# A change to a kernel

A Trainium2 kernel in raw Bass. Each change is traced through the code before it is run; then its result is given, and at the end why.

## The inputs

From the reference program:

~~~python
D_MODEL = 1024
BATCH = 1
SEQ = 512
DEPTH = 2
A_HEADS = 6
A_KDIM = 128
A_VDIM = 64
A_CHUNK = 64
B_HEADS = 6
B_HDIM = 64
B_BLOCK = 128
C_GROUPS = ((128, 1), (512, 4), (2048, 16))
C_HEADS_PER_GROUP = 4
C_HEADS = C_HEADS_PER_GROUP * len(C_GROUPS)
C_HDIM = 64
C_BLOCK = 128
D_FF = 2816
N_BRANCH = 3
N_NORMS = 6
EPS = 1e-6
NEG_BIG = -1e30
TINY = 1e-30
A_QK = A_HEADS * A_KDIM
A_V = A_HEADS * A_VDIM
B_W = B_HEADS * B_HDIM
C_W = C_HEADS * C_HDIM
C_OUT = C_HEADS_PER_GROUP * C_HDIM
IN_COLS = 2 * A_QK + 2 * A_V + 3 * B_W + 3 * C_W + N_BRANCH * D_MODEL
kernel_name = 'hybrid_hgrn2_stickbreak_dilated_macaron'
_drawn_inputs = setup_inputs
def setup_inputs(seed: int = 0) -> dict:
    key = jax.random.key(seed)
    ks = jax.random.split(key, 18)
    nrm = jax.random.normal
    f32 = jnp.float32
    return {
        'x': nrm(ks[0], (BATCH, SEQ, D_MODEL), f32),
        'c': nrm(ks[1], (BATCH, D_MODEL), f32),
        'w_ada': nrm(ks[2], (DEPTH, D_MODEL, 9 * D_MODEL), f32) * (0.5 * D_MODEL ** -0.5),
        'b_ada': nrm(ks[3], (DEPTH, 9 * D_MODEL), f32) * 0.01,
        'norm_g': 1.0 + 0.05 * nrm(ks[4], (DEPTH, N_NORMS, D_MODEL), f32),
        'ffn1_w_in': nrm(ks[5], (DEPTH, D_MODEL, 2 * D_FF), f32) * D_MODEL ** -0.5,
        'ffn1_w_out': nrm(ks[6], (DEPTH, D_FF, D_MODEL), f32) * D_FF ** -0.5,
        'w_in': nrm(ks[7], (DEPTH, D_MODEL, IN_COLS), f32) * D_MODEL ** -0.5,
        'hgrn_lb_logits': nrm(ks[8], (DEPTH, A_QK), f32),
        'hgrn_norm_g': 1.0 + 0.05 * nrm(ks[9], (DEPTH, A_VDIM), f32),
        'w_branch_a': nrm(ks[10], (DEPTH, A_V, D_MODEL), f32) * A_V ** -0.5,
        'w_branch_b': nrm(ks[11], (DEPTH, B_W, D_MODEL), f32) * B_W ** -0.5,
        'w_branch_c': nrm(ks[12], (DEPTH, C_OUT, D_MODEL), f32) * C_OUT ** -0.5,
        'w_out': nrm(ks[13], (DEPTH, D_MODEL, D_MODEL), f32) * D_MODEL ** -0.5,
        'ffn2_w_in': nrm(ks[14], (DEPTH, D_MODEL, 2 * D_FF), f32) * D_MODEL ** -0.5,
        'ffn2_w_out': nrm(ks[15], (DEPTH, D_FF, D_MODEL), f32) * D_FF ** -0.5,
    }
def setup_inputs(seed=0):
    import zlib
    import numpy as np
    out = dict(_drawn_inputs(seed))
    spreads = {}
    factors = {'b_ada': 2.873, 'hgrn_lb_logits': 4.549, 'hgrn_norm_g': 4.134}
    for name, (base, spread) in spreads.items():
        noise = np.random.default_rng([zlib.crc32(name.encode()), seed]).standard_normal(out[name].shape)
        drawn = base * np.exp(spread * noise) if base else spread * noise
        out[name] = jnp.asarray(drawn.astype(out[name].dtype))
    for name, factor in factors.items():
        out[name] = (out[name] * factor).astype(out[name].dtype)
    return out
~~~

## The kernel

This version passes the check below. Parts that the changes do not touch are left out, as marked.

~~~python
import math
from contextlib import ExitStack
import numpy as np
import concourse.bass as bass
from concourse import mybir
F32 = mybir.dt.float32
F32R = mybir.dt.float32r
U8 = mybir.dt.uint8
ALU = mybir.AluOpType
ACT = mybir.ActivationFunctionType
AX = mybir.AxisListType
P = 128
D = 1024
SEQ = 512
DEPTH = 2
KT = D // P
TT = SEQ // P
DFF = 2816
FT = DFF // P
# ... lines 20 to 28 left out
FI, FO = FT, FT // 2
# ... lines 30 to 64 left out
PREPARE_AT, HEAD_AT = {}, {}
# ... lines 66 to 72 left out
G_MIX = G_FO1 + FO
# ... lines 74 to 77 left out
NG = G_FO2 + FO
# ... lines 79 to 83 left out
TILE0 = [0]
# ... lines 85 to 87 left out
TURN_OF = {}
# ... lines 89 to 93 left out
ROW_ENDS = (G_MIX, G_FFN2, NG)
HALVED = tuple(g for e in ROW_ENDS for g in (e - 2, e - 1))
# ... lines 96 to 104 left out
ADA_ALL = 9 * D // SEQ
ADA_CHUNKS = (FI // 2, ADA_ALL - FI // 2)
ADA_FIRST = 5
ADA_OWN = ADA_ALL - ADA_FIRST - ADA_CHUNKS[0]
ADA_BEFORE = (0, ADA_CHUNKS[0])
def chunks(l, f):
    return ADA_OWN if f and l == DEPTH - 1 else ADA_CHUNKS[f]
# ... lines 112 to 130 left out
        at, n = CONST[name]
# ... lines 132 to 158 left out
def body(nc, ctx, t, out):
    slopes = alibi_slopes(C_HEADS)
    base = (nc.sbuf_base + 31) // 32 * 32
    at = [base]
# ... lines 163 to 173 left out
    WH = [sb(f"WH{i}", [P, 2048], F32R) for i in range(2)]
    WL = [sb(f"WL{i}", [P, 2048], F32R) for i in range(2)]
# ... lines 176 to 180 left out
    MOD = sb("MOD", [P, 72])
# ... lines 182 to 193 left out
    ident, ones = const("ident"), const("ones")
    GH = sb("GH", [P, FT, SEQ], F32R, phase)
    GL = sb("GL", [P, FT, SEQ], F32R, phase + FT * 2048)
    at[0] = phase + 2 * FT * 2048
    SB = [sb(f"SB{i}", [P, SEQ]) for i in range(2)]
    AW = [sb(f"AW{i}", [P, SEQ]) for i in range(2)]
    AACC = [sb("AACC0", [P, SEQ])]
# ... lines 201 to 212 left out
    WXH = [sb(f"WXH{i}", [P, 2048], F32R, phase + 45056 + 16384 * i) for i in range(2)]
    WXL = [sb(f"WXL{i}", [P, 2048], F32R, phase + 53248 + 16384 * i) for i in range(2)]
# ... lines 215 to 271 left out
    PS = ctx.enter_context(nc.psum_tensor("PS", [P, 8, 512], F32))
    XD = nc.dram_tensor("x_kept", (P, KT, SEQ), F32, kind="Internal").ap()
    per_layer, now = {}, [0]
    def sig(name, count=0):
        sem = ctx.enter_context(nc.semaphore(name))
        per_layer[sem.num] = count
        return sem
    def at(sem, n):
        return now[0] * per_layer[sem.num] + n
    const_in, c_rows_in, x_in = sig("const_in"), sig("c_rows_in"), sig("x_in")
    c_turned, c_out_of_psum, c_act, lb_exp = sig("c_turned"), sig("c_out_of_psum"), sig("c_act"), sig("lb_exp")
    lb_step, lb_part, eps_set, mask_set = sig("lb_step"), sig("lb_part"), sig("eps_set"), sig("mask_set")
    x_turned, x_out = sig("x_turned"), sig("x_out")
    rowl_in, cols_turned, cols_out = sig("rowl_in"), sig("cols_turned"), sig("cols_out")
    first_in, first_part, first_pair, first_sum, first_out = (
        [sig(f"first_in{i}") for i in range(3)], sig("first_part"), sig("first_pair"), sig("first_sum"), sig("first_out"))
    first_loaded, first_high = [sig(f"first_loaded{i}") for i in range(2)], sig("first_high")
    res_turned, res_out, stored = sig("res_turned"), [sig(f"res_out{i}") for i in range(2)], sig("stored")
    loaded = [sig(f"loaded{i}", 16 * LOADS[i]) for i in range(2)]
    w_high, w_low, w_used = sig("w_high", NG), sig("w_low", NG), sig("w_used", used_count(NG - 1))
    part_high = sig("part_high", 3 * (NM - 3))
    ngr_in, lb_out = sig("ngr_in", 16), sig("lb_out", 1)
# ... lines 294 to 300 stand in the diff
    n2_mm, n2_ln, n2_r = (sig(n) for n in ("n2_mm", "n2_ln", "n2_r"))
    u_done, h_high, h_low = (sig(n) for n in ("u_done", "h_high", "h_low"))
    a_done, silu_done, gated, g_high, g_low = (sig(n, 2 * FT) for n in ("a_done", "silu_done", "gated", "g_high", "g_low"))
    tile_done = sig("tile_done", NTILES - NM)
    tile_out = [sig(f"tile_out{i}", (NTILES + 1 - i) // 2) for i in range(2)]
    vt_turned, vt_out = sig("vt_turned", NTURNS), sig("vt_out", NTURNS)
    x_kept, x_back = sig("x_kept", 16), sig("x_back", 16)
    p_abs, p_e, p_ln, p_ls, p_t, p_sg, p_sn, p_q, p_k = (
        sig(n, A_HEADS) for n in ("p_abs", "p_e", "p_ln", "p_ls", "p_t", "p_sg", "p_sn", "p_q", "p_k"))
    p_f, p_lf, p_log, p_mask = sig("p_f", 3 * A_HEADS), sig("p_lf", 2 * A_HEADS), sig("p_log", 3 * A_HEADS), sig("p_mask", A_HEADS)
    NL = A_HEADS * A_LEVELS
    v_diff, v_decay, v_scaled, v_mm, v_out = (sig(n, NL) for n in ("v_diff", "v_decay", "v_scaled", "v_mm", "v_out"))
    i_diag, i_s0, i_diff, i_decay, i_kd, i_eb, i_qb, i_turn, i_kdt, i_u, i_o, i_oout = (
        sig(n, A_HEADS) for n in ("i_diag", "i_s0", "i_diff", "i_decay", "i_kd", "i_eb", "i_qb", "i_turn", "i_kdt",
                                  "i_u", "i_o", "i_oout"))
    i_st, kl_set, i_qk = sig("i_st", 3 * A_HEADS), sig("kl_set", 2), sig("i_qk", A_HEADS)
    gn_silu, an, an_ln, an_r = sig("gn_silu", 1), sig("an", 5), sig("an_ln", 1), sig("an_r", 1)
    b_z, b_abs, b_e, b_ln, b_sp, b_spm, b_arg, b_a, b_pv, b_out = (
        sig(n, B_HEADS) for n in ("b_z", "b_abs", "b_e", "b_ln", "b_sp", "b_spm", "b_arg", "b_a", "b_pv", "b_out"))
    units = [(h, i) for h in range(C_HEADS) for i in ((0, 2) if h < C_SLOTS else (0,))]
    NU = len(units)
    c_s, c_bias, c_max, c_sub, c_p, c_t, c_pt, c_pv, c_out = (
        sig(n, NU) for n in ("c_s", "c_bias", "c_max", "c_sub", "c_p", "c_t", "c_pt", "c_pv", "c_out"))
    c_ones, c_perm, cmb, cmb_e = sig("c_ones", 1), sig("c_perm", 16 * 16), sig("cmb", 10), sig("cmb_e", 1)
    cmb_x = sig("cmb_x", 1)
    yt_done, yt_high, yt_low = sig("yt_done", KT), sig("yt_high", KT), sig("yt_low", KT)
    g_sig = sig("g_sig", 24)
    br_done, br_mul, br_add, m_high, m_low, br_sum = (
        sig("br_done", KT // 2), sig("br_mul", KT), sig("br_add", KT), sig("m_high", KT), sig("m_low", KT), sig("br_sum", KT))
# ... lines 330 to 335 left out
    UNIT_AT[(ITEM_C + 7, 0)], UNIT_AT[(ITEM_C + 7, 3)] = NU, NU + 1
    ITEM_COMBINE, ITEM_TURN = ITEM_C + 9, ITEM_C + 10
    def post_of(g):
# ... lines 339 to 351 stand in the diff
        last = used(back + NG)
# ... lines 353 to 359 stand in the diff
        return used(G_MIX + m) if i == TILE0[m + 1] - TILE0[m] - 1 else (tile_done, at(tile_done, TILE0[m] - m + i + 1))
    def taken(tile):
        return tile_out[tile % 2], at(tile_out[tile % 2], tile // 2 + 1)
# ... lines 363 to 369 stand in the diff
        return {0: (2 + 3 * (h % 2), 0), 1: (3 + 3 * (h % 2), 0), 3: (3 + 3 * (h % 2), 384), 2: (4 + 3 * (h % 2), 0)}[i]
    ZCOL = {0: 0, 1: 512, 3: 896, 2: 1024}
    def zw(i):
# ... lines 373 to 388 left out
    with nc.Block() as block:
        @block.sync
        def _(sp):
            sp.dma_start(CT[:, :], t["const_f"]).then_inc(const_in, 16)
            sp.dma_start(LMF[:, :], t["const_m"]).then_inc(const_in, 16)
            sp.dma_start(ROWS[0:8, :], t["c"].rearrange("o (k p) -> (o k) p", p=P)).then_inc(c_rows_in, 16)
            sp.dma_start(ROWS[8:20, :], t["hgrn_lb_logits"].rearrange("l (k p) -> (l k) p", p=P)).then_inc(c_rows_in, 16)
            w = t["w_ada"].rearrange("l (k p) c -> p l k c", p=P)
            for ch in range(ADA_FIRST):
                if ch >= 3:
                    sp.wait_ge(first_part, (KT - 2) * (ch - 2))
                    sp.wait_ge(first_pair, ch - 2)
                sp.dma_start(AWB[ch % 3][:, :, :], w[:, 0, :, ch * SEQ:(ch + 1) * SEQ]).then_inc(first_in[ch % 3], 16)
                if ch == ADA_FIRST - 2:
                    for u in range(2):
                        for dst, src in first_group(t["ffn1_w_in"][0:1], u):
                            sp.dma_start(dst, src).then_inc(first_loaded[u], 16)
                if ch == 0:
                    for l in range(DEPTH):
                        sp.dma_start(ROWL[l][0:72, :], t["b_ada"][l].rearrange("(k p) -> k p", p=P)).then_inc(rowl_in, 16)
                        sp.dma_start(ROWL[l][72:120, :], t["norm_g"][l].rearrange("n (k p) -> (n k) p", p=P)).then_inc(rowl_in, 16)
                    sp.dma_start(XIN[:, :, :], t["x"].rearrange("o (t p) d -> p (o t) d", p=P)).then_inc(x_in, 16)
        @block.tensor
        def _(pe):
# ... lines 413 to 418 left out
            def chunk_sums(ch):
                if ch >= 2:
                    pe.wait_ge(first_out, ch - 1)
                pe.wait_ge(first_pair, ch + 1)
                for e, part in enumerate((AWT[ch % 2][:, 0, :], AWT[ch % 2][:, 1, :], FACC[ch % 2][:, :])):
                    if e == 2:
                        pe.wait_ge(first_part, (KT - 2) * (ch + 1))
                    for q in range(4):
                        mm = pe.matmul(PS[:, 4 + ch % 2, q:q + 1], part[:, q * P:(q + 1) * P], ones[:, 0:1],
# ... lines 428 to 437 left out
            for ch in range(1, ADA_FIRST):
                chunk_sums(ch)
        @block.scalar
        def _(act):
# ... lines 442 to 446 left out
            for ch in range(ADA_FIRST):
                act.wait_ge(first_in[ch % 3], 16 * (ch // 3 + 1))
                if ch >= 2:
                    act.wait_ge(first_sum, ch - 1)
# ... lines 451 to 455 left out
                if u >= 0:
                    act.wait_ge(first_loaded[u], 32)
                    act.activation(WH[u][:, :], RAW[u][:, :], ACT.Copy).then_inc(first_high, 1)
# ... lines 459 to 465 left out
        def _(dve):
# ... lines 467 to 479 left out
            def chunk(ch):
                for k in range(KT - 2):
                    acc, w = FACC[ch % 2][:, :], AWB[ch % 3][:, k, :]
                    if k == 0:
                        dve.wait_ge(first_in[ch % 3], 16 * (ch // 3 + 1))
                        ins = dve.tensor_scalar(acc, w, CC[:, k:k + 1], None, ALU.mult)
                    else:
                        dve.wait_ge(first_part, (KT - 2) * ch + k)
# ... lines 488 to 504 left out
            for ch in range(1, ADA_FIRST + 1):
                if ch < ADA_FIRST:
                    chunk(ch)
                dve.wait_ge(first_sum, ch)
                dve.tensor_copy(MOD[:, 4 * ch - 4:4 * ch], PS[:, 5 - ch % 2, 0:4]).then_inc(first_out, 1)
    with nc.Block() as block:
            @block.sync
            def _(sp):
                def of_layer(name):
                    return t[name][l:l + 1]
                def load(g, pieces):
                    sp.wait_ge(w_low, at(w_low, max(g - 1, 0)))
                    for dst, src in pieces:
                        sp.dma_start(dst, src).then_inc(loaded[g % 2], 16)
                def ffn(f, g0, name, g1, name_out):
# ... lines 520 to 522 left out
                    def raw(u):
                        return RAW[(g0 + u) % 2][:, :].rearrange("p (k h c) -> p k h c", k=KT, h=2)
                    def pieces(i, u, w_ada, ch0):
                        for k in range(4 * u, 4 * u + 4):
                            n = (ADA_BEFORE[f] + i) * KT + k
                            sp.wait_ge(ada_part, at(ada_part, max(KT + n - 3, 0)))
                            sp.dma_start(AW[n % 4][:, :], w_ada[:, k, (i + ch0) * SEQ:(i + ch0 + 1) * SEQ]).then_inc(ada_in[n % 4], 16)
                    for u in range(2 if f else 0):
                        load(g0 + u, [(raw(u)[:, :, h, :], w[:, :, h, u * P:(u + 1) * P]) for h in range(2)])
                    def next_group(i, u):
                        sp.wait_ge(w_low, at(w_low, i * 2 + (g0 + u + 1)))
                        for h in range(2):
                            sp.dma_start(raw(u)[:, :, h, :], w[:, :, h, (2 * i + u + 2) * P:(2 * i + u + 3) * P]).then_inc(loaded[(g0 + u) % 2], 16)
                    if f:
                        sp.wait_ge(p_log, at(p_log, 3 * A_HEADS))
                        sp.wait_ge(b_spm, at(b_spm, B_HEADS))
                        sp.wait_ge(b_arg, at(b_arg, B_HEADS))
                        sp.wait_ge(c_bias, at(c_bias, NU))
                    def group_after(n):
                        if n + 2 < FI:
                            next_group(n // 2, n % 2)
                        else:
                            row_groups(g1, name_out, n + 2 - FI, n + 3 - FI)
                    group_after(0)
                    for i in range(FI // 2):
                        for u in range(2):
                            if 2 * i + u + 1 < FI:
                                group_after(2 * i + u + 1)
                            if i < chunks(l, f):
                                if f == 0:
                                    pieces(i, u, own, ADA_FIRST)
                                elif i < ADA_OWN:
                                    pieces(i, u, own, ADA_ALL - ADA_OWN)
                                else:
# ... lines 557 to 563 stand in the diff
                def row_groups(g0, name, i0, i1):
                    w = of_layer(name).rearrange("o (g k p) c -> p (o g) k c", p=P, k=2)
                    for i in range(i0, i1):
                        raw = RAW[(g0 + i) % 2][:, :].rearrange("p (k c) -> p k c", k=2)
                        load(g0 + i, [(raw[:, k, :], w[:, i, k, :]) for k in range(2)])
                for l in range(DEPTH):
                  now[0] = l
                  if l:
                    sp.wait_ge(an, at(an, 0))
                  sp.dma_start(NGR[:, :], of_layer("hgrn_norm_g").broadcast_to([P, A_V])).then_inc(ngr_in, 16)
                  ffn(0, G_FFN1, "ffn1_w_in", G_FO1, "ffn1_w_out")
                  w = of_layer("w_in").rearrange("o (k p) c -> p (o k) c", p=P)
                  for m, (kind, c0, c1) in enumerate(MIX):
                      raw = RAW[(G_MIX + m) % 2]
                      if kind in PAIR_KINDS:
                          v = raw[:, :].rearrange("p (k h c) -> p k h c", k=KT, h=2)
                          load(G_MIX + m, [(v[:, :, h, :], w[:, :, c:c + P]) for h, c in enumerate((c0, c1))])
                      else:
                          if m == ITEM_TOKEN[1]:
                              sp.wait_ge(x_done, at(x_done, 8 * (3 * l + 1)))
                              sp.dma_start(XD[:, :, :], X[:, :, :]).then_inc(x_kept, 16)
                          v = raw[:, 0:KT * c1].rearrange("p (k c) -> p k c", k=KT)
                          load(G_MIX + m, [(v[:, k:k + 4, :], w[:, k:k + 4, c0:c0 + c1]) for k in (0, 4)])
                  for i in range(4):
                      raw = RAW[(G_BR + i) % 2][:, :].rearrange("p (k c) -> p k c", k=KT)
                      load(G_BR + i, [(raw[:, k0:k0 + n, :],
                                       of_layer(name).rearrange("o (k p) c -> p (o k) c", p=P)[:, :, 256 * i:256 * i + 256])
                                      for name, k0, n in (("w_branch_a", 0, 3), ("w_branch_b", 3, 3), ("w_branch_c", 6, 2))])
                  row_groups(G_WO, "w_out", 0, 4)
                  sp.wait_ge(br_mul, at(br_mul, KT))
                  sp.dma_start(X[:, :, :], XD[:, :, :]).then_inc(x_back, 16)
                  ffn(1, G_FFN2, "ffn2_w_in", G_FO2, "ffn2_w_out")
                  if l + 1 < DEPTH:
                    for u in range(2):
                        load(NG + u, first_group(t["ffn1_w_in"][l + 1:l + 2], u))
                for i in range(TT):
                    sp.wait_ge(res_out[0], at(res_out[0], 2 * (i + 1) if i < 2 else 3 + i))
                    if i >= 2:
                        sp.wait_ge(res_out[1], at(res_out[1], i - 1))
                    sp.dma_start(out[0, i * P:(i + 1) * P, :], XIN[:, i, :]).then_inc(stored, 16)
                sp.wait_ge(stored, at(stored, 16 * TT))
            @block.tensor
            def _(pe):
# ... lines 607 to 610 left out
                def pair_sums(b, half):
                    cols = HALVES[half]
                    for q in range(4):
                        if q == 0:
                            pe.wait_ge(y_pair, at(y_pair, 8 * b + 4 * half + 4))
                        mm = pe.matmul(y_at(half, 7), ones, YSQ[:, 2 * q, cols], start=(q == 0), stop=True, skip_group_check=True)
                    mm.then_inc(n1_mm, 1)
                def x_sum(p, half, q):
                    pe.wait_ge(x_sq, at(x_sq, 8 * p + 4 * half + q + 1))
                    for e in range(2):
                        mm = pe.matmul(y_at(half, 0), ones, XSQ[q][:, e, :],
# ... lines 622 to 626 left out
                def first_pair(p, g0, done):
                    pe.wait_ge(w_low, at(w_low, g0 + 2))
                    w4 = [[w[:, :].rearrange("p (k h c) -> p k h c", k=KT, h=2) for w in halves_of(g0 + u)]
# ... lines 630 to 646 left out
                def ffn_in(p, f, g0):
                    def group(u):
                        wh = WH[(g0 + u) % 2][:, :].rearrange("p (k h c) -> p k h c", k=KT, h=2)
                        wl = WL[(g0 + u) % 2][:, :].rearrange("p (k h c) -> p k h c", k=KT, h=2)
                        for half in range(2):
                            for k in range(KT):
                                mm = three(PS[:, 2 * u + half, :], wh[:, k, half, :], wl[:, k, half, :],
# ... lines 654 to 676 stand in the diff
                        cols = HALVES[half]
                        for k in range(2):
                            mm = three(y_at(half, j), wh[:, k, j * P:(j + 1) * P], wl[:, k, j * P:(j + 1) * P],
                                       rh(2 * i + k)[:, cols], rl(2 * i + k)[:, cols], i == 0 and k == 0 and j % 2 == 0, True, True)
                        return mm
                    for i in range(n - 2):
                        pe.wait_ge(w_low, at(w_low, g0 + i + 1))
# ... lines 684 to 690 left out
                    pe.wait_ge(w_low, at(w_low, g0 + n))
# ... lines 692 to 715 left out
                def ffn_out(f, g0, b):
                    def ready(i):
                        pe.wait_ge(g_low, at(g_low, FT * f + 2 * i + 2))
                    def bank_free(half, j):
# ... lines 720 to 726 stand in the diff
                def output(half):
                    pe.wait_ge(x_done, at(x_done, 8 * (3 * DEPTH - 1) + 4 * half + 4))
                    for i in range(2):
# ... lines 730 to 733 left out
                def project(m, k):
                    kind, c0, c1 = MIX[m]
                    slot = (G_MIX + m) % 2
                    if k == 0:
                        pe.wait_ge(w_low, at(w_low, G_MIX + m + 1))
                    if kind in TURNED_KINDS:
                        nk = c1 // P
                        i, k0, width = k * nk // 8, k * nk % 8, SEQ
                        wh = WH[slot][:, 0:KT * c1].rearrange("p (k h c) -> p k h c", k=KT, h=nk)
                        wl = WL[slot][:, 0:KT * c1].rearrange("p (k h c) -> p k h c", k=KT, h=nk)
                    elif kind in TOKEN_KINDS:
                        i, k0, nk, width = k // 2, 4 * (k % 2), 4, c1
                        wh = WH[slot][:, 0:KT * width].rearrange("p (k c) -> p k c", k=KT)
                        wl = WL[slot][:, 0:KT * width].rearrange("p (k c) -> p k c", k=KT)
                    else:
                        i, k0, nk, width = k // 4, 2 * (k % 4), 2, SEQ
# ... lines 750 to 756 stand in the diff
                    o = PS[:, bank(tile), 0:width]
                    for kk in range(k0, k0 + nk):
                        if kind in TOKEN_KINDS:
# ... lines 760 to 763 left out
                    if k0 + nk == KT:
                        mm.then_inc(w_used if k == 7 else tile_done, 1)
                def turn_values(tile):
                    n = TURN_OF[tile]
                    pe.wait_ge(*taken(tile))
# ... lines 769 to 771 left out
                def a_head(h, k):
                    aq, ab, ak = AQ[h % 2], AB[h % 2], AK[h % 2]
                    if k == 0:
                        pe.wait_ge(i_qk, at(i_qk, h + 1))
                        pe.wait_ge(i_s0, at(i_s0, h))
                        pe.matmul(PS[:, 4, :], ones, QB[h % 2][:, :], start=True, stop=True).then_inc(i_diag, 1)
# ... lines 778 to 810 left out
                def b_scores(h):
                    pr = slice((h % 2) * HD, (h % 2) * HD + HD)
                    pe.wait_ge(*taken(TILE0[ITEM_PAIR[h // 2]] + 1))
# ... lines 814 to 843 left out
                def c_scores(n):
                    h, t0 = units[n]
                    pair, pr = h // 2, slice((h % 2) * HD, (h % 2) * HD + HD)
                    pe.wait_ge(*taken(TILE0[ITEM_C + pair] + 1))
# ... lines 848 to 861 left out
                def c_values(n):
                    h, t0 = units[n]
                    if n == 0:
                        pe.wait_ge(*taken(TILE0[ITEM_C] - 1))
                        pe.wait_ge(*taken(TILE0[ITEM_C] - 2))
# ... lines 867 to 875 left out
                def turn_mixed(ft):
# ... lines 877 to 880 left out
                    pe.wait_ge(yt_low, at(yt_low, max(ft - 3, 0)))
                    src, c = (OA, ft) if ft < 3 else (OB, ft - 3) if ft < 6 else (OF, ft - 6)
                    for i in range(TT):
# ... lines 884 to 890 stand in the diff
                    if (m, k) in HEAD_AT:
                        a_head(*HEAD_AT[(m, k)])
                    if m in ITEM_TOKEN[1:] and k == 2:
# ... lines 894 to 911 left out
                def merge():
                    pe.wait_ge(yt_low, at(yt_low, KT))
                    pe.wait_ge(*taken(NTILES - 1))
                    pe.wait_ge(*taken(NTILES - 2))
                    for q in range(4):
                        pe.wait_ge(w_low, at(w_low, G_BR + q + 1))
                        wh = WH[(G_BR + q) % 2][:, :].rearrange("p (k c) -> p k c", k=KT)
                        wl = WL[(G_BR + q) % 2][:, :].rearrange("p (k c) -> p k c", k=KT)
                        for u in range(2):
                            j = 2 * q + u
                            pe.wait_ge(br_mul, at(br_mul, max(j - 1, 0)))
                            for n, (k0, k1) in enumerate(((0, 3), (3, 6), (6, 8))):
                                for k in range(k0, k1):
                                    mm = three(PS[:, 3 * (j % 2) + n, :], wh[:, k, u * P:(u + 1) * P], wl[:, k, u * P:(u + 1) * P],
                                               YH[k][:, :], YL[k][:, :], k == k0, k == k1 - 1)
                            mm.then_inc((br_done, w_used)[u], 1)
                def merged_free(half, j):
                    pe.wait_ge(br_mul, at(br_mul, {(1, 4): KT - 2, (0, 0): KT - 1}.get((half, j), KT)))
                def merged(i):
                    pe.wait_ge(m_low, at(m_low, 2 * i + 2))
                now[0] = 0
# ... lines 933 to 935 left out
                for l in range(DEPTH):
                    now[0] = l
# ... lines 938 to 943 stand in the diff
                            mixers(m, k)
                    merge()
                    rows_product(G_WO, 4, lambda k: HH[:, k, :], lambda k: HL[:, k, :], merged, 3 * l + 1, merged_free)
                    ffn_in(3 * l + 2, 1, G_FFN2)
# ... lines 948 to 951 left out
            def _(act):
                def high(g):
                    act.wait_ge(*landed(g))
                    if (now[0], g) > (0, 1):
                        act.wait_ge(*free(g))
                    n = group_columns(g % NG)
                    act.activation(halves_of(g)[0][:, 0:n], RAW[g % 2][:, 0:n], ACT.Copy).then_inc(w_high, 1)
                def high_part(m, q):
                    g = G_MIX + m
                    slot, n = g % 2, group_columns(g) // 4
# ... lines 962 to 964 left out
                    act.activation(WH[slot][:, q * n:(q + 1) * n], RAW[slot][:, q * n:(q + 1) * n], ACT.Copy).then_inc(w_high if q == 3 else part_high, 1)
# ... lines 966 to 990 left out
                def input_high(p, half, j):
                    cols, c = HALVES[half], 24 * (p % 3) + j
                    act.wait_ge(u_done, at(u_done, 16 * p + 8 * half + j + 1))
                    act.activation(HH[:, j, cols], U[:, j, cols], ACT.Identity, bias=MOD[:, c:c + 1]).then_inc(h_high, 1)
# ... lines 995 to 1059 left out
                def a_prepare(h, k):
                    if k == 0:
                        act.wait_ge(*taken(TILE0[ITEM_HEAD[h]]))
                        act.wait_ge(*taken(TILE0[ITEM_HEAD[h]] + 1))
                        act.wait_ge(p_mask, at(p_mask, h))
                        act.wait_ge(p_log, at(p_log, 3 * h))
                        act.activation(W1[:, :, :], QF[:, :, :], ACT.Abs).then_inc(p_abs, 1)
                        act.wait_ge(p_abs, at(p_abs, h + 1))
                        act.activation(W1[:, :, :], W1[:, :, :], ACT.Exp, scale=-1.0).then_inc(p_e, 1)
                        act.wait_ge(p_e, at(p_e, h + 1))
                        act.activation(W1[:, :, :], W1[:, :, :], ACT.Ln, bias=1.0).then_inc(p_ln, 1)
                    if k == 2:
                        act.wait_ge(p_t, at(p_t, h + 1))
                        act.activation(W2[:, :, :], W2[:, :, :], ACT.Exp).then_inc(p_sg, 1)
                        act.activation(AK[h % 2][:, :], AK[h % 2][:, :], ACT.Exp).then_inc(p_sn, 1)
                    if k == 3:
                        act.wait_ge(p_sn, at(p_sn, h + 1))
                        act.activation(AK[h % 2][:, :], AK[h % 2][:, :], ACT.Copy, scale=OML[:, h:h + 1]).then_inc(p_k, 1)
                    if k == 5:
                        act.wait_ge(p_f, at(p_f, 3 * h + 3))
                        act.wait_ge(v_diff, at(v_diff, A_LEVELS * max(h - 1, 0)))
                        act.wait_ge(i_diff, at(i_diff, max(h - 1, 0)))
                        act.activation(AB[h % 2][:, :], W1[:, 0, :], ACT.Ln).then_inc(p_lf, 1)
                        act.activation(W1[:, 1, :], W1[:, 1, :], ACT.Ln, scale=LN_LIFT).then_inc(p_lf, 1)
# ... lines 1084 to 1111 left out
                def gates_silu():
                    ag, agt = ITEM_TOKEN[2], ITEM_TOKEN[3]
                    act.wait_ge(*taken(TILE0[ag + 1] - 1))
                    act.wait_ge(*taken(TILE0[ag + 1] - 2))
                    act.wait_ge(vt_out, at(vt_out, TURN_OF[TILE0[agt]] + 1))
# ... lines 1117 to 1184 left out
                def gate_sigmoids(i0, i1):
                    for i in range(i0, i1):
                        act.wait_ge(*taken(TILE0[ITEM_GATE[i // 2]] + i % 2))
# ... lines 1188 to 1222 left out
            def _(dve):
                def columns(l, c0, c1, before, pre_of, post_of):
                    dve.tensor_tensor(MOD[:, c0:c1], MOD[:, c0:c1], COLS[:, l, c0:c1], ALU.add).then_inc(ada_cols, 1)
                    dve.wait_ge(ada_cols, at(ada_cols, before + 1))
                    mod = MOD[:, :].rearrange("p (s v k) -> p s v k", s=3, v=3)
                    gains = COLS[:, l, 72:120].rearrange("p (s u k) -> p s u k", s=3, u=2)
                    for s in pre_of:
                        dve.scalar_tensor_tensor(PRE[:, s, :], mod[:, s, 1, :], 1.0, gains[:, s, 0, :],
                                                 ALU.add, ALU.mult).then_inc(ada_cols, 1)
                    for s in post_of:
                        dve.scalar_tensor_tensor(POST[:, s, :], mod[:, s, 2, :], 1.0 if s == 1 else 0.5,
                                                 gains[:, s, 1, :], ALU.mult, ALU.mult).then_inc(ada_cols, 1)
# ... lines 1235 to 1258 left out
                def input_low(p, half, j):
                    cols, c = HALVES[half], 24 * (p % 3) + j
                    dve.wait_ge(h_high, at(h_high, 16 * p + 8 * half + j + 1))
                    dve.scalar_tensor_tensor(HL[:, j, cols], U[:, j, cols], MOD[:, c:c + 1],
# ... lines 1263 to 1300 left out
                def low(g):
                    n = group_columns(g % NG)
# ... lines 1303 to 1306 left out
                def low_part(m, q):
                    g = G_MIX + m
                    slot, n = g % 2, group_columns(g) // 4
# ... lines 1310 to 1314 left out
                    ins = dve.tensor_tensor(WL[slot][:, part], RAW[slot][:, part], WH[slot][:, part].bitcast(F32), ALU.subtract)
                    if q == 3:
                        ins.then_inc(w_low, 1)
                def row_groups(g0, n):
                    for i in range(n):
                        low(g0 + i + 2)
                def ffn_in(f, g0):
# ... lines 1322 to 1334 stand in the diff
                    dve.wait_ge(w_used, at(w_used, i * 2 + used_count(g0 + u)))
                    dve.tensor_tensor(SB[u][:, :], SB[u][:, :], PS[:, 2 * u + 1, :], ALU.mult).then_inc(gated, 1)
                    if (i, u) != (0, 0) or (l, f) == (0, 0):
                        low(g0 + 2 * i + u + 2)
                    dve.wait_ge(g_high, at(g_high, n))
                    dve.tensor_tensor(GL[:, 2 * i + u, :], SB[u][:, :], GH[:, 2 * i + u, :].bitcast(F32), ALU.subtract).then_inc(g_low, 1)
                def ada_pieces(f, i, u):
                    for k in range(4 * u, 4 * u + 4):
                        n = (ADA_BEFORE[f] + i) * KT + k
                        acc, w = AACC[i % 2][:, :], AW[n % 4][:, :]
                        dve.wait_ge(ada_in[n % 4], at(ada_in[n % 4], 16 * (n // 4 + 1)))
                        if k == 0:
                            dve.wait_ge(ada_sum, at(ada_sum, max(ADA_BEFORE[f] + i - 1, 0)))
                            ins = dve.tensor_scalar(acc, w, CC[:, k:k + 1], None, ALU.mult)
                        else:
                            dve.wait_ge(ada_part, at(ada_part, n + KT))
                            ins = dve.scalar_tensor_tensor(acc, w, CC[:, k:k + 1], acc, ALU.mult, ALU.add)
                        ins.then_inc(ada_part, 1)
                def ada_columns(f, i):
                    dve.wait_ge(ada_sum, at(ada_sum, ADA_BEFORE[f] + i + 1))
                    ch = i + ADA_FIRST if f == 0 else i + ADA_ALL - ADA_OWN if i < ADA_OWN else i - ADA_OWN
                    dve.tensor_copy(MOD[:, 4 * ch:4 * ch + 4], PS[:, 4 + i % 2, 0:4]).then_inc(ada_out, 1)
                def take(m, i):
                    kind, c0, width = MIX[m]
                    if kind == "a":
                        return
                    dve.wait_ge(*projected(m, i))
                    tile = TILE0[m] + i
                    ps = PS[:, bank(tile), :]
                    if kind in TURNED_KINDS:
                        dst = VT[TURN_OF[tile] % 2][:, :]
# ... lines 1366 to 1377 left out
                    elif kind == "b":
                        p = ITEM_PAIR.index(m)
                        if p == 0:
                            dve.wait_ge(*taken(i))
# ... lines 1382 to 1402 left out
                def take_turned(tile):
                    n = TURN_OF[tile]
                    m = max(x for x in range(NM) if TILE0[x] <= tile)
# ... lines 1406 to 1408 left out
                    if kind == "cvt":
                        head = (c0 - COL_CV) // HD + 2 * (tile - TILE0[m])
# ... lines 1411 to 1415 left out
                def a_prepare(h, k):
                    if k == 0:
                        dve.wait_ge(*taken(TILE0[ITEM_HEAD[h]] + 1))
                    if k == 1:
                        dve.wait_ge(p_ln, at(p_ln, h + 1))
                        dve.scalar_tensor_tensor(W2[:, :, :], QF[:, :, :], 0.0, W1[:, :, :], ALU.min, ALU.subtract).then_inc(p_ls, 1)
                        dve.wait_ge(p_ls, at(p_ls, h + 1))
                        dve.wait_ge(i_diag, at(i_diag, max(h - 1, 0)))
                        dve.tensor_tensor(AK[h % 2][:, :], W2[:, 1, :], QF[:, 1, :], ALU.subtract).then_inc(p_t, 1)
                    if k == 3:
# ... lines 1426 to 1431 stand in the diff
                        dve.tensor_scalar(MK[:, :], W1[:, 0, :], 1.0 / LN_LIFT, None, ALU.is_lt).then_inc(p_mask, 1)
                        dve.wait_ge(p_mask, at(p_mask, h + 1))
                        dve.tensor_scalar(W1[:, 0, :], W1[:, 0, :], 1.0 / LN_LIFT, None, ALU.max).then_inc(p_f, 1)
                    if k == 6:
                        if h == 0:
                            dve.wait_ge(mix_const, at(mix_const, 16))
                        dve.wait_ge(p_lf, at(p_lf, 2 * h + 2))
                        dve.tensor_scalar(W1[:, 1, :], W1[:, 1, :], -math.log(LN_LIFT), None, ALU.add).then_inc(p_log, 1)
                        dve.wait_ge(p_log, at(p_log, 3 * h + 1))
                        dve.wait_ge(p_mask, at(p_mask, h + 1))
                        dve.copy_predicated(AB[h % 2][:, :], MK[:, :], W1[:, 1, :]).then_inc(p_log, 1)
                        dve.wait_ge(p_log, at(p_log, 3 * h + 2))
                        dve.tensor_tensor_scan(AB[h % 2][:, :], const("reset"), AB[h % 2][:, :], 0.0, ALU.mult, ALU.add).then_inc(p_log, 1)
# ... lines 1445 to 1461 left out
              PS[0:keys, 2 + n % 2, 0:256].rearrange("p (c b r) -> p c b r", c=TT, r=half)).then_inc(v_out, 1)
# ... lines 1463 to 1480 left out
               level_view(aq[:, :], k, 1), level_view(AE[n % 2][:, :], k, 1), ALU.mult).then_inc(v_scaled, 1)
# ... lines 1482 to 1593 left out
                                          w[4].unsqueeze(3).broadcast_to([P, TT, C_SLOTS, HD]), ALU.mult).then_inc(cmb, 1)
                def mixers(m, k):
                    if (m, k) == (2, 0):
# ... lines 1597 to 1610 stand in the diff
                    if (m, k) in HEAD_AT:
                        a_head(*HEAD_AT[(m, k)])
                    if m in ITEM_TOKEN[1:]:
# ... lines 1614 to 1632 left out
                now[0] = 0
                columns(0, 0, 4 * ADA_FIRST, 0, (0,), ())
                dve.wait_ge(ada_cols, at(ada_cols, 2))
                for half in range(2):
                    inputs(0, half)
                for l in range(DEPTH):
                    now[0] = l
# ... lines 1640 to 1652 stand in the diff
                                low(G_BR)
                            mixers(m, k)
                    take(NM - 1, 1)
# ... lines 1656 to 1668 left out
                        if j % 2:
                            low(G_BR + j // 2 + 2)
                    row_groups(G_WO, 2)
# ... lines 1672 to 1682 stand in the diff
            @block.gpsimd
            def _(pool):
                def a_head(h, k):
# ... lines 1686 to 1690 left out
                def mixers(m, k):
                    if (m, k) in HEAD_AT:
                        a_head(*HEAD_AT[(m, k)])
                    if (m, k) == (2, 0):
                        pool.wait_ge(*used(G_MIX + 1))
# ... lines 1696 to 1709 left out
                for l in range(DEPTH):
                    now[0] = l
# ... lines 1712 to 1735 left out
~~~

## The check

Each version is built for the chip and then run in the instruction-level simulator with its race detector on. The run must end, and the outputs must be finite and agree with the reference within bounds. A version can fail by a data race, a semaphore race, a deadlock, NaN or inf, wrong values, a read of memory that it has not written, or a refusal by the build. The simulator fills memory that was never written with NaN and refuses most reads of bytes that still belong to an earlier tile.

## Change 1, to the kernel above

~~~diff
--- before.py
+++ after.py
@@ -294,7 +294,7 @@
     mix_const = sig("mix_const", 16)
     ada_in = [sig(f"ada_in{j}", 16 * 18 * KT // 4) for j in range(4)]
     ada_part, ada_sum, ada_out, ada_cols = (
-        sig("ada_part", 19 * KT), sig("ada_sum", 18), sig("ada_out", 18), sig("ada_cols", 9))
+        sig("ada_part", 19 * KT), sig("ada_sum", 18), sig("ada_out", 18), sig("ada_cols", 10))
     y_done, y_copied, y_sq, y_pair = (sig(n) for n in ("y_done", "y_copied", "y_sq", "y_pair"))
     n1_mm, n1_ln, n1_r = (sig(n) for n in ("n1_mm", "n1_ln", "n1_r"))
     z_done, x_done, x_sq = (sig(n) for n in ("z_done", "x_done", "x_sq"))
@@ -339,13 +339,12 @@
         return 3 * now[0] + [g >= e for e in ROW_ENDS].count(True)
     def used(g):
         return (y_done, Y_ENDS * (post_of(g) + 1)) if g in HALVED else (w_used, at(w_used, used_count(g)))
-    def beside(g):
-        return g % NG in HALVED
+    def from_stage(g):
+        g += NG * (now[0] > 0)
+        return min((g - e for e in ROW_ENDS + (NG + G_MIX,) if g - e >= -2), default=99)
     def free(g):
-        if beside(g):
-            back = min(e for e in ROW_ENDS if e > g) - 4
-        else:
-            back = g - (4 if beside(g - 2) else 2)
+        d = from_stage(g)
+        back = g - {-1: 3, 0: 3, 1: 4, 2: 3, 3: 3}.get(d, 2)
         if back >= 0:
             return used(back)
         now[0] -= 1
@@ -353,7 +352,11 @@
         now[0] += 1
         return last
     def halves_of(g):
-        return (WXH[g % 2], WXL[g % 2]) if beside(g) else (WH[g % 2], WL[g % 2])
+        d = from_stage(g)
+        if d in (-2, 1):
+            return WXH[d > 0], WXL[d > 0]
+        slot = (g + (d in (-1, 0))) % 2
+        return WH[slot], WL[slot]
     def landed(g):
         return loaded[g % 2], at(loaded[g % 2], 16 * (LOADS[g % 2] * (g // NG) + loads_until(g % NG)))
     def projected(m, i):
@@ -363,7 +366,7 @@
     def y_at(half, j):
         return PS[:, 4 * half + j // 2, HALVES[j % 2]]
     def bank(tile):
-        return tile if tile < 4 else tile % 2
+        return tile if tile < 8 else tile % 2
     def cols_of(half, e):
         return slice(HALVES[half].start + e * P, HALVES[half].start + (e + 1) * P)
     def z_at(i, h):
@@ -557,7 +560,8 @@
                                     pieces(i, u, other, -ADA_OWN)
                     row_groups(g1, name_out, 2, 4)
                     if f == 0:
-                        sp.wait_ge(ada_out, at(ada_out, ADA_CHUNKS[0]))
+                        sp.wait_ge(ada_part, at(ada_part, KT * (ADA_CHUNKS[0] + 1)))
+                        sp.wait_ge(ada_out, at(ada_out, ADA_CHUNKS[0] - 1))
                         c = 2 * P
                         sp.dma_start(CT[:, c:], t["const_f"][:, c:]).then_inc(mix_const, 16)
                     row_groups(g1, name_out, 4, FO)
@@ -654,23 +658,21 @@
                                            HH[:, k, :], HL[:, k, :], k == 0, k == KT - 1)
                             mm.then_inc((a_done, w_used)[half], 1)
                     first_pair(p, g0, lambda i: (a_done, w_used)[i])
-                    def ada(i):
-                        pe.wait_ge(ada_part, at(ada_part, i * KT + (ADA_BEFORE[f] + 2) * KT))
-                        pe.wait_ge(ada_out, at(ada_out, max(ADA_BEFORE[f] + i - 1, 0)))
-                        for q in range(4):
-                            mm = pe.matmul(PS[:, 4 + i % 2, q:q + 1], AACC[i % 2][:, q * P:(q + 1) * P], ones[:, 0:1],
-                                           start=True, stop=True)
-                        mm.then_inc(ada_sum, 1)
                     n = chunks(l, f)
                     for i in range(1, FI // 2):
                         for u in range(2):
                             pe.wait_ge(w_low, at(w_low, i * 2 + (g0 + u + 1)))
                             pe.wait_ge(gated, at(gated, i * 2 + (FT * f + u - 1)))
                             group(u)
-                            if (i, u) == (1, 0):
-                                ada(0)
-                            if u and i < n:
-                                ada(i)
+                            if u and i <= n:
+                                ada(f, i - 1)
+                def ada(f, i):
+                    pe.wait_ge(ada_part, at(ada_part, i * KT + (ADA_BEFORE[f] + 2) * KT))
+                    pe.wait_ge(ada_out, at(ada_out, max(ADA_BEFORE[f] + i - 1, 0)))
+                    for q in range(4):
+                        mm = pe.matmul(PS[:, 4 + i % 2, q:q + 1], AACC[i % 2][:, q * P:(q + 1) * P], ones[:, 0:1],
+                                       start=True, stop=True)
+                    mm.then_inc(ada_sum, 1)
                 def rows_product(g0, n, rh, rl, ready, b, bank_free):
                     def column(i, j, half):
                         wh, wl = (w[:, :].rearrange("p (k c) -> p k c", k=2) for w in halves_of(g0 + i))
@@ -720,7 +722,7 @@
                         if (half, j) == (1, 4):
                             pe.wait_ge(x_done, at(x_done, 8 * b))
                         if half and j == 0:
-                            pe.wait_ge(ada_out, at(ada_out, ADA_BEFORE[f] + chunks(l, f)))
+                            pe.wait_ge(ada_out, at(ada_out, ADA_BEFORE[f] + chunks(l, f) - (chunks(l, f) == FI // 2)))
                         if not half and j in (0, 4):
                             pe.wait_ge(gated, at(gated, FT * (f + 1) - (j == 0)))
                     rows_product(g0, FO, lambda k: GH[:, k, :], lambda k: GL[:, k, :], ready, b, bank_free)
@@ -750,7 +752,7 @@
                         wh = WH[slot][:, :].rearrange("p (k h c) -> p k h c", k=KT, h=2)
                         wl = WL[slot][:, :].rearrange("p (k h c) -> p k h c", k=KT, h=2)
                     tile = TILE0[m] + i
-                    if k0 == 0:
+                    if k0 == 0 and tile >= 8:
                         pe.wait_ge(tile_out[tile % 2], at(tile_out[tile % 2], tile // 2))
                         if tile - 2 in TURN_OF:
                             pe.wait_ge(vt_out, at(vt_out, TURN_OF[tile - 2] + 1))
@@ -884,7 +886,7 @@
                         mm = pe.transpose(PS[:, 2 + ft % 4, i * P:(i + 1) * P], src[:, i, c * P:(c + 1) * P], ident)
                     mm.then_inc(yt_done, 1)
                 def mixers(m, k):
-                    if k == 1 and m and TILE0[m] - 1 in TURN_OF:
+                    if k == 2 and TILE0[m] - 1 in TURN_OF:
                         turn_values(TILE0[m] - 1)
                     if k == 5 and MIX[m][0] == "cvt":
                         turn_values(TILE0[m])
@@ -938,6 +940,7 @@
                     ffn_in(3 * l, 0, G_FFN1)
                     ffn_out(0, G_FO1, 3 * l)
                     first_pair(3 * l + 1, G_MIX, lambda i: (tile_done, w_used)[i])
+                    ada(0, ADA_CHUNKS[0] - 1)
                     for m in range(2, NM):
                         for k in range(8):
                             project(m, k)
@@ -1322,13 +1325,13 @@
                     n = chunks(l, f)
                     for i in range(FI // 2):
                         for u in range(2):
+                            ffn_tile(f, g0, i, u)
+                            if u == 0 and 1 < i <= n + 1:
+                                ada_columns(f, i - 2)
+                            if (i, u) == (FI // 2 - 1, 1) and n == FI // 2:
+                                ada_columns(f, i - 1)
                             if i < n:
                                 ada_pieces(f, i, u)
-                            ffn_tile(f, g0, i, u)
-                            if u == 0 and 1 <= i <= n:
-                                ada_columns(f, i - 1)
-                    if n == FI // 2:
-                        ada_columns(f, n - 1)
                 def ffn_tile(f, g0, i, u):
                     n = FT * f + 2 * i + u + 1
                     dve.wait_ge(silu_done, at(silu_done, n))
@@ -1426,6 +1429,7 @@
                         dve.wait_ge(p_sg, at(p_sg, h + 1))
                         dve.tensor_tensor(AQ[h % 2][:, :], QF[:, 0, :], W2[:, 0, :], ALU.mult).then_inc(p_q, 1)
                         dve.tensor_scalar(W1[:, 0, :], W2[:, 1, :], OML[:, h:h + 1], LBC[:, h:h + 1], ALU.mult, ALU.add).then_inc(p_f, 1)
+                    if k == 4:
                         dve.wait_ge(p_f, at(p_f, 3 * h + 1))
                         dve.tensor_scalar(W1[:, 1, :], W1[:, 0, :], TINY, 1.0 / LN_LIFT * 2, ALU.max, ALU.min).then_inc(p_f, 1)
                         dve.wait_ge(p_log, at(p_log, 3 * h))
@@ -1597,14 +1601,14 @@
                         take(1, 0)
                     if k == 0:
                         take(m - 1, TILE0[m] - TILE0[m - 1] - 1)
-                    if (m, k) in PREPARE_AT:
-                        a_prepare(*PREPARE_AT[(m, k)])
                     if MIX[m][0] in TOKEN_KINDS:
                         if k in (2, 4, 6):
                             take(m, k // 2 - 1)
                     elif k == 4 and TILE0[m + 1] - TILE0[m] == 2:
                         take(m, 0)
-                    if k == 2 and m and TILE0[m] - 1 in TURN_OF:
+                    if (m, k) in PREPARE_AT:
+                        a_prepare(*PREPARE_AT[(m, k)])
+                    if k == 3 and TILE0[m] - 1 in TURN_OF:
                         take_turned(TILE0[m] - 1)
                     if k == 6 and MIX[m][0] == "cvt":
                         take_turned(TILE0[m])
@@ -1640,13 +1644,17 @@
                     dve.tensor_scalar(OML[:, :], LB[:, l, :], -1.0, 1.0, ALU.mult, ALU.add).then_inc(lb_out, 1)
                     dve.tensor_copy(LBC[:, :], LB[:, l, :]).then_inc(ada_part, KT)
                     ffn_in(0, G_FFN1)
-                    dve.wait_ge(ada_out, at(ada_out, ADA_CHUNKS[0]))
-                    columns(l, 4 * ADA_FIRST, 4 * (ADA_ALL - ADA_OWN), 2, (1, 2), (0, 1))
-                    dve.wait_ge(ada_cols, at(ada_cols, 7))
+                    dve.wait_ge(ada_out, at(ada_out, ADA_CHUNKS[0] - 1))
+                    columns(l, 4 * ADA_FIRST, 4 * (ADA_ALL - ADA_OWN - 1), 2, (1,), (0, 1))
+                    dve.wait_ge(ada_cols, at(ada_cols, 6))
                     row_groups(G_FO1, FO - 2)
                     boundary(3 * l, G_MIX)
                     for m in range(2, NM):
                         for k in range(8):
+                            if (m, k) == (2, 7):
+                                ada_columns(0, ADA_CHUNKS[0] - 1)
+                                columns(l, 4 * (ADA_ALL - ADA_OWN - 1), 4 * (ADA_ALL - ADA_OWN), 6, (2,), ())
+                                dve.wait_ge(ada_cols, at(ada_cols, 8))
                             if 1 <= k <= 4 and m < NM - 1:
                                 low_part(m + 1, k - 1)
                             if (m, k) == (NM - 1, 3):
@@ -1672,11 +1680,11 @@
                     boundary(3 * l + 1, G_FFN2)
                     ffn_in(1, G_FFN2)
                     dve.wait_ge(ada_out, at(ada_out, ADA_BEFORE[1] + chunks(l, 1)))
-                    columns(l, 4 * (ADA_ALL - ADA_OWN), 72, 7, (), (2,))
-                    dve.wait_ge(ada_cols, at(ada_cols, 9))
+                    columns(l, 4 * (ADA_ALL - ADA_OWN), 72, 8, (), (2,))
+                    dve.wait_ge(ada_cols, at(ada_cols, 10))
                     if l + 1 < DEPTH:
-                        columns(l + 1, 0, 4 * ADA_FIRST, 9, (0,), ())
-                        dve.wait_ge(ada_cols, at(ada_cols, 11))
+                        columns(l + 1, 0, 4 * ADA_FIRST, 10, (0,), ())
+                        dve.wait_ge(ada_cols, at(ada_cols, 12))
                     row_groups(G_FO2, FO - 2)
                     boundary(3 * l + 2, NG)
                 output()
~~~

### Trace

1. Hunks in order.
 - `ada_cols` per layer 9 -> 10.
 - `beside` becomes `from_stage`; `free` and `halves_of` get new distances and slots over WH, WL, WXH, WXL.
 - `bank(tile)` is the tile number for tiles below 8.
 - The sync wait before the `CT[:, c:]` load becomes `ada_part` plus `ada_out` one lower.
 - PE `ada` is issued one trip later, and `ada(0, 10)` after `first_pair` of the mixer.
 - The half-1 bank wait on `ada_out` is one lower for 11 chunks.
 - `project` waits on `tile_out` only from tile 8.
 - `turn_values` and `take_turned` move to k 2 and 3.
 - DVE: `ffn_tile` comes before the columns and pieces; part of `a_prepare` moves to k 4; `a_prepare` goes after the takes; the last `ada_columns` and a second `columns` move to (2, 7).

2. Constants. FT = FI = 22, FO = 11, ADA_ALL = 18, ADA_CHUNKS = (11, 7), ADA_OWN = 18 - 5 - 11 = 2. For f = 0 the chunks are i = 0..10, which are columns chunks 5..15 of MOD, columns 20..63.

3. `ada_cols`. The first call after FFN1 gives 1 + 1 + 2 = 4, so 2 -> 6, and the wait is 6. The call at (2, 7) gives 1 + 1, so 8. The third gives 1 + 1, so 10. The next layer's gives 12 = 10 + 2. All waits match the per-layer 10. MOD columns 20..59 come first. With columns 16..19, made by the earlier call, they hold all that PRE 1, POST 0 and POST 1 need; PRE 2 reads 56..63 and is made after chunk 15. The counts close.

4. Does the DVE reordering in `ffn_in` deadlock? At u = 0 of trip i, `ada_columns(f, i - 2)` waits for `ada_sum` i - 1 (plus the base), from `ada(f, i - 2)`, which PE issues after group (i - 1, 1). That group needs `w_low` and `gated` of earlier tiles, which DVE has issued. At (10, 1), `ada_columns(0, 9)` needs `ada(0, 9)`, issued at i = 10, u = 1. It needs `ada_part` of 9 * 8 + 16 = 88, given by the 8 of the LBC copy plus ten chunks. No cycle here.

5. Weight slots around an end e in layer 0. d = -2: WX 0, back e-4. d = -1: slot e%2, back e-4, the previous user. d = 0: slot (e+1)%2, back e-3, the previous user. d = 1: WX 1, back e-3. d = 2: slot e%2, back e-1. d = 3: slot (e+1)%2, back e. Each frees the slot's last holder. WX 1 covers GL rows 8..15 (offsets 61440 to 77824 against 45056 + 2048 per row); for the FFN ends group e-3 is i = 8, and row 15 is read by i = 7, so that closes too. PE's direct `WH[(g0 + u) % 2]` is used only from d = 2 on, where the slot is the plain parity.

6. Layer 1. `g += NG` and the list has only NG + G_MIX beyond NG, so at G_FFN2 and NG of layer 1 the plain parity and back 2 apply. Group e then waits for `y_done` of the whole product. Writer and reader both call `halves_of`, so they agree. Whether the later release can block DVE inside `boundary` depends on lines left out.

7. The sync wait. `ada_part` 8 * 12 = 96 is reached by the LBC copy and 88 pieces; `ada_out` 10 covers the reads of both accumulators through i = 9. AACC 0 with chunk 10 must live until `ada(0, 10)`. Which mixer buffers lie over it is in lines left out.

8. PSUM. `ada(0, 10)` writes `PS[:, 4 + i % 2, q:q + 1]`, so bank 4, columns 0..3. Its wait is `ada_part` 96 and `ada_out` 9. It stands between `first_pair(3 * l + 1, G_MIX, ...)` and `for m in range(2, NM)`. Its reader is `dve.tensor_copy(MOD[:, 4 * ch:4 * ch + 4], PS[:, 4 + i % 2, 0:4])` with ch = 15, issued by DVE at (m, k) = (2, 7).

9. What else uses bank 4 between them? `first_pair` makes two tiles for each of two groups, as the old `tile if tile < 4` for banks 0..3 reflects, so TILE0[2] = 4. PE's next instruction block is `project(2, 0)`: tile = 4 + 0, `o = PS[:, bank(tile), 0:width]`. The old `bank(4)` was 0; the new one is 4. The product covers columns 0..3.

10. Is there a wait that holds tile 4 until DVE has copied the sum? The wait at `k0 == 0` now applies only to `tile >= 8`, and it names `tile_out`, not `ada_out`. The visible lines of `project` hold only `w_low` for G_MIX + 3. PE runs in program order, so tile 4's first matmul, with start, overwrites the four sums directly after `ada(0, 10)`. Could DVE be fast enough to read first? Its program has the copy only at (2, 7), after `take(2, ·)` at k = 2 or k = 4. If item 2 is not kind "a", that take waits for `projected(2, 0)`, so tile 4 is complete in bank 4 before DVE reaches the copy. The read is then ordered after the overwrite and returns projection values.

11. Effect. MOD 60..63 receive entries of tile 4 (different for every partition, size about one) instead of the scale's four chunks. `columns(..., 6, (2,), ())` puts them in PRE 2 for k = 4..7, half of the channels of the FFN2 input, in both layers. The values stay finite. Should item 2 be kind "a", `take` returns with no wait, and the copy would be unordered with tile 4's write, a race. Item 0 is the one that the (2, 0) code does not take, which suits item 0 being the head; item 2's kind is left out.

12. Remaining places. Tiles 5..7 use banks 5..7, last read in half 1 of the boundary, which the high and low inputs of half 1 follow before `first_pair` can end. The moved `p_f` piece keeps its waits. `turn_values` and `take_turned` move together, one step each.

13. Weighing. The bank-4 overwrite is fixed by PE program order and happens on every schedule. The doubts of steps 6 and 7 rest on unseen lines. The forecast is finite outputs that miss the bounds, with a race as the second possibility.

Verdict before the run: it gives wrong values (chance of passing: 6 in 100).

### Result

The version failed with a data race.

~~~text
PsumBankConflict: PSUM bank conflict (core 0): DVE READ(PS) and the earlier PE WRITE(PS) both use PSUM bank 4, partitions 0-31, and nothing orders them: the earlier instruction is PE instruction #2682 and engine DVE is only synchronized with PE instructions through #2651.
Prior Instruction I-4456 :  PE Matmult wait:S[i_s0]>=0 out=[dt.float32@PS_set+2048:[[4096, 128], [1, 512]]] in=[dt.float32@QB0_135_set:[[512, 128], [1, 512]], dt.float32@CT_58_set+128:[[2560, 128], [1, 128]]] start_tensor_calc=True stop_tensor_calc=True tile_size=(128, 128) tile_position=(0, 0)  update:S[i_diag]++1
Current Instruction I-22371 : DVE TensorCopy wait:S[ada_sum]>=11 out=[dt.float32@MOD_62_set+60:[[72, 128], [1, 4]]] in=[dt.float32@PS_set+2048:[[4096, 128], [1, 4]]]  update:S[ada_out]++1
~~~

## Trying a fix

The DVE copy waiting for `ada_sum` 11 reads bank 4, columns 0 to 3. PE #2682, the `i_diag` matmul of `a_head(0, 0)`, writes all of bank 4, and DVE is ordered with PE only through #2651. Steps 9 and 10 found the missing hold at tile 4 but not this second overwriter. `ada(0, ADA_CHUNKS[0] - 1)` leaves its sums there, and PE goes on without an `ada_out` wait. A repair needs that wait before `project(2, 0)`, covering both writes. The copy must then move from (2, 7) to (2, 0), since the takes before it would otherwise wait for the held projection. The same block also lets `columns` read MOD straight after the copy, with no wait on `ada_out`; that is mended too.

~~~diff
--- before.py
+++ after.py
@@ -942,4 +942,5 @@
                     first_pair(3 * l + 1, G_MIX, lambda i: (tile_done, w_used)[i])
                     ada(0, ADA_CHUNKS[0] - 1)
+                    pe.wait_ge(ada_out, at(ada_out, ADA_CHUNKS[0]))
                     for m in range(2, NM):
                         for k in range(8):
@@ -1652,6 +1653,7 @@
                     for m in range(2, NM):
                         for k in range(8):
-                            if (m, k) == (2, 7):
+                            if (m, k) == (2, 0):
                                 ada_columns(0, ADA_CHUNKS[0] - 1)
+                                dve.wait_ge(ada_out, at(ada_out, ADA_CHUNKS[0]))
                                 columns(l, 4 * (ADA_ALL - ADA_OWN - 1), 4 * (ADA_ALL - ADA_OWN), 6, (2,), ())
                                 dve.wait_ge(ada_cols, at(ada_cols, 8))
~~~

PE now starts tile 4 and every later use of bank 4 only after the eleventh copy, and DVE reaches that copy before any take that needs tile 4. The copy needs only `ada_sum` 11, so no cycle shows in the printed lines, and the counts stay 11 and 8. The remaining risk is a fault hidden behind this one: the new banks 5 to 7, or the weight slots of layer 1, against lines left out. Chance of passing: 70 in 100.

The patched version deadlocked.

~~~text
DeadlockException: Deadlock detected!
simulate(): machine quiescent with 49 timeline(s) still parked — deadlock:
  core 0 I-1588: parked on SemWait { wait: SyncWait { sync_type: semaphore, id: 133, ant_name: Some("w_low"), wait_mode: sem_ge_imm, wait_value: Some(188), wait_reg: None }, receive_overhead_ns: 0 }
  core 0 I-16106: parked on DeviceAcquire { device: Engine { engine: PE, component: WAIT_STAGE }, role: OTHER, parts: DeviceParts { mask: 65535, mode: 0 } }
  core 0 I-16106: parked on SemWait { wait: SyncWait { sync_type: semaphore, id: 148, ant_name: Some("y_copied"), wait_mode: sem_ge_imm, wait_value: Some(5), wait_reg: None }, receive_overhead_ns: 29 }
  core 0 I-16107: parked on DeviceAcquire { device: Engine { engine: PE, component: WAIT_STAGE }, role: OTHER, parts: DeviceParts { mask: 65535, mode: 0 } }
[cut]
~~~

### A second try, on top of the first

The bank conflict is gone and a fault that it hid shows, the one step 6 left open. SP is parked on `w_low` 188, PE on `y_copied` 5; the message is cut. `y_copied` has no per-layer base, so 5 likely belongs to the second product of layer 1; 188 fits SP's first `next_group` wait of its FFN2. `from_stage` lists no end `NG + G_FFN2`, so there `free` of group e gives e-2. That group is in `HALVED`, and its release is `y_done` of the whole product. The engine held there likely owes PE the `y_copied` increment that the product awaits. In layer 0 the same group waits only for e-3. A repair must list this end for layer 1. The end 2 * NG needs no entry, as no group follows it.

~~~diff
--- before.py
+++ after.py
@@ -342,5 +342,5 @@
     def from_stage(g):
         g += NG * (now[0] > 0)
-        return min((g - e for e in ROW_ENDS + (NG + G_MIX,) if g - e >= -2), default=99)
+        return min((g - e for e in ROW_ENDS + (NG + G_MIX, NG + G_FFN2) if g - e >= -2), default=99)
     def free(g):
         d = from_stage(g)
~~~

With the end listed, layer 1 uses the same slots and releases around G_FFN2 as layer 0, which ran through them: e waits for e-3 and e-2 sits in WX 0. Writers and readers share `halves_of`, so no new mismatch arises and no count moves. What remains is the last product, with plain parity in layer 1, and the final values, which no run has reached yet; both look sound in the printed lines. Chance of passing: 83 in 100.

The patched version passed the check.

The pass confirms the two patches together; the patched version was not run on a chip. It cures both faults, and no run tested the added DVE wait on `ada_out` alone. PE gives up starting `project(2, 0)` before the copy. "the takes before it would otherwise wait" guesses at item 2's kind, a left-out line. Try 2's readings of `y_copied` 5 and of 188 (which needs NM), and its view that the held engine owes PE the `y_copied` increment, rest on left-out lines and a cut message; the passing run fits them.

## Why change 1 failed

The rule for the first fault comes from the message and the Trainium skill's page "PSUM — Partial Sum Buffer": two engines on one bank and quadrant need an order, and a collision raises an error and gives wrong data. A chip can meet this fault. Before the change every chunk of `ada` was summed inside `ffn_in`, and PE's half-1 wait on `ada_out` for all these chunks kept later users off bank 4. DVE's wait before `columns` ordered the MOD read in the same way.

The second fault is a slot released too late. A group needed at the end of a product must not wait for the completion of that same product, if the engine held by the wait still owes the product a step. The old `beside` reduced g modulo NG, so it knew every end in both layers, and group e waited for e-4. `from_stage` lists absolute ends, so each one of layer 1 that has groups after it must be named.

The trace in hindsight. Steps 8 to 10 found the right bank and the right missing guard but stopped at the first overwriter. Step 9 asks "What else uses bank 4 between them?" and answers only with tile 4. No step visited `a_head`, whose k == 0 branch prints `PS[:, 4, :]` after waits on `i_qk` and `i_s0`.

Step 11 allowed a race only "should item 2 be kind "a"". Ordering the read after tile 4 says nothing about the next PE write, so step 13 ranked wrong values first although the race detector speaks before any comparison. For the same reason the copy need not return tile 4's values, as steps 10 and 11 say: the matmul of `a_head` may have replaced them. The overwrite by tile 4 still follows from the code, and the patch orders it after the copy.

Step 6 saw that group e of layer 1 waits for `y_done` of the whole product and left the blocking open; the first try's run deadlocked, and naming that end cured it. The counts of steps 3 and 5 hold. But step 3 checked only the `ada_cols` waits, and no step saw that at (2, 7) `columns` reads MOD 60..63 straight after the copy that writes them with no wait on `ada_out` 11; program order on DVE alone does not make such a read safe.

To carry over. When a PSUM result is made or read later in a kernel with hard-wired banks, list every other access to that bank and quadrant, by any engine, until the read has completed, not only the next write, and name what orders each one. When a periodic rule for buffer slots becomes a list of ends, check every layer's ends against the list.
